# A change to a kernel

A Trainium2 kernel in Tile. Each change is traced through the code before it is run; then its result is given, and at the end why.

## The inputs

From the reference program:

~~~python
D_MODEL = 1024
BATCH = 1
SEQ = 2048
DEPTH = 1
CHUNK = 64
MIX_WIDTH = D_MODEL
RET_WIDTH = MIX_WIDTH // 2
RWKV_WIDTH = MIX_WIDTH - RET_WIDTH
RET_HEADS = 4
RET_HEAD_DIM = RET_WIDTH // RET_HEADS
RWKV_HEAD_DIM = 64
RWKV_HEADS = RWKV_WIDTH // RWKV_HEAD_DIM
DECAY_LORA = 64
AAA_LORA = 64
GATE_LORA = 128
RWKV_COLS = 3 * RWKV_WIDTH + DECAY_LORA + AAA_LORA + GATE_LORA
IN_COLS = 4 * RET_WIDTH + RWKV_COLS
N_GROUPS = 4
EXPERTS_PER_GROUP = 8
N_EXPERTS = N_GROUPS * EXPERTS_PER_GROUP
TOP_K = 2
D_EXPERT = 512
MOE_BLOCK = 128
ROPE_BASE = 10000.0
NORM_EPS = 1e-6
RET_GN_EPS = 1e-5
RWKV_GN_EPS = 64e-5
kernel_name = 'hymba_retnet_rwkv7_hiermoe_block'
_drawn_inputs = setup_inputs
def setup_inputs(seed: int = 0) -> dict:
    key = jax.random.key(seed)
    ks = jax.random.split(key, 24)
    L, D = DEPTH, D_MODEL
    nrm = lambda k, shape, s: jax.random.normal(k, shape, jnp.float32) * s
    return {
        'x': nrm(ks[0], (BATCH, SEQ, D), 1.0),
        'norm1_gain': 1.0 + nrm(ks[1], (L, D), 0.02),
        'w_in': nrm(ks[2], (L, D, IN_COLS), D ** -0.5),
        'ret_gn_gain': 1.0 + nrm(ks[3], (L, RET_WIDTH), 0.02),
        'rwkv_mu': jax.random.uniform(ks[4], (L, RWKV_COLS), jnp.float32),
        'rwkv_w0': nrm(ks[5], (L, RWKV_WIDTH), 0.5) + 0.5,
        'rwkv_w_up': nrm(ks[6], (L, DECAY_LORA, RWKV_WIDTH), 0.5 * DECAY_LORA ** -0.5),
        'rwkv_a0': nrm(ks[7], (L, RWKV_WIDTH), 0.5),
        'rwkv_a_up': nrm(ks[8], (L, AAA_LORA, RWKV_WIDTH), 0.5 * AAA_LORA ** -0.5),
        'rwkv_g_up': nrm(ks[9], (L, GATE_LORA, RWKV_WIDTH), GATE_LORA ** -0.5),
        'rwkv_k_k': 0.85 + nrm(ks[10], (L, RWKV_WIDTH), 0.05),
        'rwkv_k_a': 1.0 + nrm(ks[11], (L, RWKV_WIDTH), 0.05),
        'rwkv_r_k': nrm(ks[12], (L, RWKV_HEADS, RWKV_HEAD_DIM), 0.1),
        'rwkv_gn_gain': 1.0 + nrm(ks[13], (L, RWKV_WIDTH), 0.02),
        'w_out': nrm(ks[14], (L, MIX_WIDTH, D), MIX_WIDTH ** -0.5),
        'norm2_gain': 1.0 + nrm(ks[15], (L, D), 0.02),
        'w_route_group': nrm(ks[16], (L, D, N_GROUPS), D ** -0.5),
        'b_route_group': nrm(ks[17], (L, N_GROUPS), 0.01),
        'w_route_expert': nrm(ks[18], (L, D, N_EXPERTS), D ** -0.5),
        'b_route_expert': nrm(ks[19], (L, N_EXPERTS), 0.01),
        'w_gate': nrm(ks[20], (L, N_EXPERTS, D, D_EXPERT), D ** -0.5),
        'w_up': nrm(ks[21], (L, N_EXPERTS, D, D_EXPERT), D ** -0.5),
        'w_down': nrm(ks[22], (L, N_EXPERTS, D_EXPERT, D), D_EXPERT ** -0.5),
        'final_norm_gain': 1.0 + nrm(ks[23], (D,), 0.02),
    }
def setup_inputs(seed=0):
    import zlib
    import numpy as np
    out = dict(_drawn_inputs(seed))
    spreads = {}
    factors = {'ret_gn_gain': 13.111,
     'rwkv_k_k': 24.046,
     'rwkv_gn_gain': 14.589,
     'b_route_group': 24.42,
     'b_route_expert': 14.198,
     'final_norm_gain': 8.472,
     'norm2_gain': 4.261}
    for name, (base, spread) in spreads.items():
        noise = np.random.default_rng([zlib.crc32(name.encode()), seed]).standard_normal(out[name].shape)
        drawn = base * np.exp(spread * noise) if base else spread * noise
        out[name] = __import__('jax').numpy.asarray(drawn.astype(out[name].dtype))
    for name, factor in factors.items():
        out[name] = (out[name] * factor).astype(out[name].dtype)
    return out
~~~

## The kernel

This version passes the check below. Parts that the changes do not touch are left out, as marked.

~~~python
import math
from contextlib import ExitStack
import numpy as np
import concourse.bass as bass
import concourse.tile as tile
from concourse import mybir
F32 = mybir.dt.float32
F32R = mybir.dt.float32r
BF16 = mybir.dt.bfloat16
I32 = mybir.dt.int32
AF = mybir.ActivationFunctionType
ALU = mybir.AluOpType
AX = mybir.AxisListType
PSUM = bass.MemoryType.PSUM
DRAM = bass.MemoryType.DRAM
S = 2048
TS = 2176
D = 1024
G = 512
NG = S // G
SG = 256
C0 = math.exp(-0.5)
ADL, ADB = (0, 1), 0
PRI, PRW, PRF, PRC, PRO = 2000, 10000, 6000, 10000, 0
PB = (2,) * 6 + (1,) * 4
XPL = (1, 3, 5)
NAH = 0
NFS = 6
FB = (2, 2, 2, 2, 2, 2, 2, 1, 1)
NRAW, NSP = 8, ((4, 0, 0), (4, 0, 0), (4, 0, 0))
SPLITS = ("av ap av vp", "av ap av av", "av ap av vp")
PRP, PRQ, PRN, PRA, PRM, PRT = 2000, 7000, 8, 6, 0, 0
RSC = 128.0 ** -0.5
PC = {"mu": (0, 14), "w0": (14, 4), "a0": (18, 4), "k_k": (22, 4), "k_a": (26, 4), "r_k": (30, 4),
      "gn": (34, 4), "rgn": (38, 4)}
CC = {}
def _const_blob():
    p = np.arange(128)
    parts = []
    def add(name, a):
        a = np.asarray(a, np.float32).reshape(128, -1)
        off = sum(x.shape[1] for x in parts)
        CC[name] = (off, a.shape[1])
        parts.append(a)
    same = (p[:, None] // 64 == p[None, :] // 64).astype(np.float32)
    add("ident", np.eye(128))
    add("blk2", 2.0 * same)
    add("sel2", 2.0 * (np.arange(8)[None, None, :] == 2 * np.arange(4)[None, :, None] + (p // 64)[:, None, None]))
    s, t = p[:, None] % 64, p[None, :] % 64
    add("maskp", np.where(p[None, :] < 64, s < t, s <= t))
    g = 1.0 - np.exp2(-5.0 - np.arange(4, dtype=np.float64))
    lg = np.log(g)
    m, n = p[:, None], p[None, :]
    add("scanm", np.broadcast_to((np.arange(128) % 64 != 0).astype(np.float32)[None], (128, 128)))
    cst = np.ascontiguousarray(np.concatenate(parts, 1))
    parts.clear()
    dm = []
    for h in range(4):
        e = np.exp(lg[h] * np.abs(n - m))
        dm.append(np.where((m // 64) <= (n // 64), e, 0.0) * RSC)
    add("dmask", np.concatenate(dm, 1))
    add("qdec", np.stack([np.exp(lg[h] * (p + 1.0)) * RSC for h in range(4)], 1))
    add("kdec", np.stack([np.exp(lg[h] * (127.0 - p)) for h in range(4)], 1))
    return cst, np.ascontiguousarray(np.concatenate(parts, 1)), [float(x) for x in np.exp(lg * 128.0)]
CST, CSG, G128 = _const_blob()
def _xident():
    xi = np.zeros((4, 32, 8, 32), np.float32)
    for q in range(4):
        for r in range(8):
            xi[q, :, r, 4 * r + q] = 1.0
    return xi.reshape(128, 8, 32)
def _const_blob2():
    p = np.arange(128)
    off, parts = {}, []
    def add(name, a):
        a = np.asarray(a, np.float32)
        off[name] = (sum(x.shape[1] for x in parts), a.shape[1])
        parts.append(a)
    add("ident", np.eye(128))
    add("tris", (p[:, None] < p[None, :]))
    add("ones", np.ones((128, 128)))
    add("tokv", np.arange(16)[None, :] * 128 + p[:, None])
    row = lambda a: np.broadcast_to(np.asarray(a, np.float32)[None], (128, len(a)))
    add("i4", row(np.arange(4)))
    add("i8", row(np.arange(8)))
    add("eoff", row(np.arange(32) * float(TS)))
    return np.ascontiguousarray(np.concatenate(parts, 1)), off
CST2, C2 = _const_blob2()
SPARE = np.tile((S + np.arange(TS) % 128).astype(np.float32).reshape(16, -1), (8, 1))
def _rope_tables():
    half = 64
    inv = np.float32(10000.0) ** (-(np.arange(half, dtype=np.float32)) / np.float32(half))
    inv = (10000.0 ** (-np.arange(half, dtype=np.float64) / half)).astype(np.float32)
    ang = (np.arange(S, dtype=np.float32)[None, :] * inv[:, None]).astype(np.float32)
    c, s = np.cos(ang.astype(np.float64)), np.sin(ang.astype(np.float64))
    return (np.concatenate([c, c], 0).astype(np.float32), np.concatenate([s, -s], 0).astype(np.float32))
def build(tc, A, out, dbg=None, phases=3):
    nc = tc.nc
    V, SC, GP, PE, SY = nc.vector, nc.scalar, nc.gpsimd, nc.tensor, nc.sync
    es = ExitStack()
    dram = es.enter_context(tc.tile_pool(name="dram", bufs=1, space=DRAM))
    pf_d = dram.tile([14, 128, S], F32, name="pf_d")
    mx_d = dram.tile([8, 128, S], F32, name="mx_d")
    h_d = dram.tile([S + 128, D], F32, name="h_d")
    xt_d = dram.tile([S, D], F32, name="xt_d")
    tab_d = dram.tile([32 * TS, 1], F32, name="tab_d")
    tw_d = dram.tile([32 * TS, 1], F32, name="tw_d")
    nl_d = dram.tile([16, 32, 32, 32], F32, name="nl_d")
    xl_d = dram.tile([16, 32, 32, 32], F32, name="xl_d")
    def mk(lab):
        if dbg is not None:
            dbg.setdefault("marks", []).append((lab, int(nc.get_next_instruction_name()[2:])))
    def mm(o, l, r, start=True, stop=True):
        PE.matmul(o, l, r, start=start, stop=stop)
    def rsqrt(pool, v, n, tag):
        y = pool.tile([128, n], F32, name=f"rs_y{n}", tag=f"rsy{n}")
        t = pool.tile([128, n], F32, name=f"rs_t{n}", tag=f"rst{n}")
        hx = pool.tile([128, n], F32, name=f"rs_h{n}", tag=f"rsh{n}")
        V.tensor_scalar(y.bitcast(I32), v.bitcast(I32), 1, None, op0=ALU.arith_shift_right)
        V.tensor_scalar(y.bitcast(I32), y.bitcast(I32), -1.0, float(0x5F3759DF), op0=ALU.mult, op1=ALU.add)
        V.tensor_scalar(hx, v, -0.5, None, op0=ALU.mult)
        for _ in range(3):
            V.tensor_tensor(t, y, y, op=ALU.mult)
            V.tensor_tensor(t, t, hx, op=ALU.mult)
            V.scalar_tensor_tensor(y, t, 1.5, y, op0=ALU.add, op1=ALU.mult)
        return y
    def split_w(hl, raw):
        SC.copy(hl[:, 0], raw)
        V.tensor_tensor(hl[:, 1], raw, hl[:, 0].bitcast(F32), op=ALU.subtract)
    def split_ps(ps, dst_h, dst_l):
        SC.copy(dst_h, ps)
        V.tensor_tensor(dst_l, ps, dst_h.bitcast(F32), op=ALU.subtract)
    rw, ga = ExitStack(), ExitStack()
    def opener(stack, side):
        return lambda n, b, **kw: stack.enter_context(tc.tile_pool(name=n, bufs=b, side=side, reuse_waits="tile", **kw))
    lp, gp = opener(rw, "left"), opener(ga, "right")
    tr, rp, sm, cp = lp("tr", 8), lp("rp", 1), lp("sm", 2), lp("cp", 1)
    pb, pr, py, pz = lp("pb", 2, space=PSUM), lp("pr", 1, space=PSUM), lp("py", 1, space=PSUM), lp("pz", 1, space=PSUM)
    gc, xp, ntp = gp("gc", 1), gp("xp", 1), gp("ntp", 1)
    wh, wr, ev, rk, rc = gp("wh", 3), gp("wr", 4), gp("ev", 3), gp("rk", 2), gp("rc", 4)
    pj, pkb = gp("pj", 2, space=PSUM), gp("pk", 1, space=PSUM)
    if True:
        cst = cp.tile([128, CST.shape[1]], F32, name="cst")
        SY.dma_start(cst, A["cst"])
        csg = gc.tile([128, CSG.shape[1]], F32, name="csg")
        SY.dma_start(csg, A["csg"])
        def cc(n, t=cst):
            o, w = CC[n]
            return t[:, o:o + w]
        ident, blk2, sel2, maskp = cc("ident"), cc("blk2"), cc("sel2"), cc("maskp")
        scanm, dmask, qdec, kdec = cc("scanm"), cc("dmask", csg), cc("qdec", csg), cc("kdec", csg)
        pcol = cp.tile([128, 42], F32, name="pcol")
        SY.dma_start(pcol, A["pcol"])
        def pcl(n, i):
            o, _ = PC[n]
            return pcol[:, o + i:o + i + 1]
        def pcr(n):
            o, w = PC[n]
            return pcol[:, o:o + w]
        pd = cp.tile([128, 14 + 4 * 4], F32, name="pd")
# ... lines 161 to 166 left out
        hrg = cp.tile([128, 4], F32, name="hrg")
        V.tensor_scalar(hrg, pcr("rgn"), 0.5, None, op0=ALU.mult)
        hrk = cp.tile([128, 4], F32, name="hrk")
        V.tensor_scalar(hrk, pcr("r_k"), 0.5, None, op0=ALU.mult)
        lw = cp.tile([128, 2, 512], F32, name="lw")
# ... lines 172 to 174 left out
        g1c = cp.tile([128, 8], F32, name="g1c")
        SY.dma_start(g1c, A["g1c"])
        prevc = cp.tile([128, 14], F32, name="prevc")
        V.memset(prevc, 0.0)
        epsn = cp.tile([128, 1], F32, name="epsn")
        V.memset(epsn, 1e-6)
        sbd = cp.tile([128, 4, 128], F32, name="sbd")
        V.memset(sbd, 0.0)
        srt = gc.tile([128, 4, 128], F32, name="srt")
        V.memset(srt, 0.0)
        inv_ = [cp.tile([128, 4, 2, 128], F32, name=f"inv{i}") for i in range(2)]
        for b_ in inv_:
            GP.memset(b_, 0.0)
        mbd = cp.tile([128, 4, 128], F32, name="mbd")
        GP.memset(mbd, 0.0)
        wbd = cp.tile([128, 4, 128], F32, name="wbd")
        GP.memset(wbd, 0.0)
        def soon():
            return tc.high_priority(offset=PRI)
        def wchunk(src):
            raw = wr.tile([128, 512], F32, name="wraw")
            SY.dma_start(raw, src)
            hl = wh.tile([128, 2, 512], F32R, name="whl")
            with soon():
                SC.copy(hl[:, 0], raw)
                V.tensor_tensor(hl[:, 1], raw, hl[:, 0].bitcast(F32), op=ALU.subtract)
            return hl
        def gemm_fm(i, nT):
            ps = pj.tile([128, 512], F32, name="pj")
            for kh in range(2):
                hl = wchunk(A["win"][i, :, kh * 512:(kh + 1) * 512])
                for k in range(4):
                    wa, wb = (hl[:, z, k * 128:(k + 1) * 128] for z in range(2))
                    n = nT[kh * 4 + k]
                    mm(ps, wa, n[:, 0], kh + k == 0, False)
                    mm(ps, wa, n[:, 1], False, False)
                    mm(ps, wb, n[:, 0], False, kh == 1 and k == 3)
            return ps
        def gemm_v(i, nT):
            ps = [pj.tile([128, 2, 256], F32, name="pj") for _ in range(2)]
# ... lines 215 to 226 left out
        XN = {}
        def norm_a(g):
            ss = sm.tile([128, 4, 2], F32, name="ss1")
            for tt in range(4):
                r0 = g * G + tt * 128
                if g == 0:
                    xr = ntp.tile([128, 2, 512], F32, name=f"nT{tt}")
                    SY.dma_start(xr.rearrange("p z c -> p (z c)"), A["x"][r0:r0 + 128, :])
                for hf in range(2):
                    if g == 0:
                        xt = xr[:, hf]
                    else:
                        xt = ev.tile([128, 512], F32, name="ev")
# ... lines 240 to 242 left out
            for k in range(8):
                xs.append(xp.tile([128, 512], F32, name=f"x{k}"))
                SY.dma_start(xs[k], A["xt"][k * 128:(k + 1) * 128, g * G:(g + 1) * G])
            v = sm.tile([128, 4], F32, name="v1")
# ... lines 247 to 249 left out
        def norm_b(g):
            (xs, rs), nT = XN.pop(g), []
            ps = pj.tile([128, 512], F32, name="pj")
            for tt in range(4):
                mm(ps[:, tt * 128:(tt + 1) * 128], rs[:, tt:tt + 1].to_broadcast([128, 128]), ident, tt == 0, tt == 3)
            rsb = ev.tile([128, 512], F32, name="ev")
            with soon():
                SC.copy(rsb, ps)
            for k in range(8):
                n = ntp.tile([128, 2, 512], F32R, name=f"nT{k}")
# ... lines 260 to 266 left out
        def rwkv_proj(g, nT):
            for ti in (12, 13, 4, 5, 6, 7, 0, 1, 2, 3, 8, 9, 10, 11):
                ps = gemm_fm(12 + ti, nT)
                fo = ev.tile([128, 512], F32, name="ev")
# ... lines 271 to 282 left out
        def head_center(y, nh, hd, eps, sq):
            y3 = y.rearrange("p (h d) -> p h d", h=nh)
            s1 = sm.tile([128, nh], F32, name=f"hs{nh}", tag=f"hs{nh}")
            V.tensor_reduce(s1, y3, axis=AX.X, op=ALU.add)
            V.tensor_scalar(s1, s1, -1.0 / hd, None, op0=ALU.mult)
            GP.tensor_tensor(y3, y3, s1[:, :, None].to_broadcast([128, nh, hd]), op=ALU.add)
            SC.activation(sq, y, AF.Square)
            v1 = sm.tile([128, nh], F32, name=f"hv{nh}", tag=f"hv{nh}")
            V.tensor_reduce(v1, sq.rearrange("p (h d) -> p h d", h=nh), axis=AX.X, op=ALU.add)
            V.tensor_scalar(v1, v1, 1.0 / hd, eps, op0=ALU.mult, op1=ALU.add)
            rs = rsqrt(sm, v1, nh, "hn")
            GP.tensor_tensor(y3, y3, rs[:, :, None].to_broadcast([128, nh, hd]), op=ALU.mult)
        ST, FN = {}, {}
        def rwkv_prep(u):
            t0 = u * 128
            mk(f'prep{u}')
            ar = rp.tile([128, 4, 2, 128], F32, name="ar", bufs=2)
            pt = rp.tile([128, 4, 2, 2, 128], F32, name="pt", bufs=2)
            bkt = rp.tile([128, 2, 512], F32, name="bkt", bufs=2)
            uv = rp.tile([128, 2, 512], F32, name="uv", bufs=2)
            bon = rp.tile([128, 4, 128], F32, name="bon", bufs=3)
            wc = rp.tile([128, 4, 2], F32, name="wc", bufs=2)
            def tmp(tag="tr", **kw):
                return tr.tile([128, 512], F32, name=tag, tag=tag, **kw)
            f3 = lambda x: x.rearrange("p (f t) -> p f t", f=4)
            c8 = lambda x: x.rearrange("p (c t) -> p c t", t=64)
            lo = tr.tile([128, 128], F32, name="lo", bufs=1)
            lg = tr.tile([128, 128], F32, name="lg", bufs=3)
            kt, rt, vt = tmp(), tmp(), tmp()
            SY.dma_start(lo, pf_d[12, :, t0:t0 + 128])
            SY.dma_start(lg, pf_d[13, :, t0:t0 + 128])
            for dst, b in ((kt, 4), (rt, 0), (vt, 8)):
                SY.dma_start(f3(dst), pf_d[b:b + 4, :, t0:t0 + 128].rearrange("f p t -> p f t"))
            psw = pb.tile([128, 4, 128], F32, name="pb")
            for i in range(4):
                mm(psw[:, i], lw[0:64, 0, i * 128:(i + 1) * 128], lo[0:64], i == 0, i == 3)
            psa = pb.tile([128, 4, 128], F32, name="pb")
            for i in range(4):
                mm(psa[:, i], lw[64:128, 0, i * 128:(i + 1) * 128], lo[64:128], i == 0, i == 3)
            sg_, ta, kkr, kk2 = tmp(), tmp(), tmp(), tmp()
            for i in range(4):
                SC.activation(f3(sg_)[:, i], psw[:, i], AF.Tanh, bias=hw0[:, i:i + 1], scale=0.5)
# ... lines 325 to 327 left out
            GP.tensor_scalar(sg_, sg_, 0.5, 0.5, op0=ALU.mult, op1=ALU.add)
            iw, wt = tmp(), sg_
            for i in range(4):
                V.tensor_tensor_scan(f3(iw)[:, i], scanm, f3(sg_)[:, i], 0.0, op0=ALU.mult, op1=ALU.add)
            SC.activation(wt, iw, AF.Exp, scale=-C0)
            SC.activation(iw, iw, AF.Exp, scale=C0)
            pss = pb.tile([128, 8], F32, name="pb")
            for i in range(4):
                mm(pss, f3(kk2)[:, i], sel2[:, i * 8:(i + 1) * 8], i == 0, i == 3)
            inv8 = sm.tile([128, 8], F32, name="inv8")
# ... lines 338 to 340 left out
            psi = pb.tile([128, 4, 128], F32, name="pb")
# ... lines 342 to 349 left out
            bk = tr.tile([128, 8, 128], F32, name="bk", bufs=1)
# ... lines 351 to 363 left out
            psb = pb.tile([128, 4, 128], F32, name="pb")
            mm(psb.rearrange("p f t -> p (f t)"), blk2, rt)
            V.tensor_tensor(bon, psb, f3(vt), op=ALU.mult)
            psv = pb.tile([128, 512], F32, name="pb")
# ... lines 368 to 376 left out
            for i in range(0, 4, 2):
                for h in range(2):
                    hs = slice(h * 64, h * 64 + 64)
                    psp = pb.tile([128, 4, 128], F32, name="pb")
# ... lines 381 to 386 left out
                pst = pb.tile([128, 2, 2, 128], F32, name="pb")
# ... lines 388 to 396 left out
            ln = rp.tile([128, 32, 32], F32, name="ln")
            xl = rp.tile([128, 8, 32], F32, name="xl")
            tm = rp.tile([128, 80], F32, name="tm")
# ... lines 400 to 411 left out
        def rwkv_inv(u):
# ... lines 413 to 416 left out
            t1s = rp.tile([128, 4, 32], F32, name="t1s")
            t2s = rp.tile([128, 4, 32], F32, name="t2s")
# ... lines 419 to 426 left out
            ps = py.tile([128, 3, 4, 32], F32, name="psi")
# ... lines 428 to 439 left out
        def rwkv_chain(u):
# ... lines 441 to 443 left out
            for c in range(2):
                psr = pr.tile([128, 8, 64], F32, name="psr")
# ... lines 446 to 449 left out
                rs_ = rp.tile([128, 4, 64], F32, name="rs_")
# ... lines 451 to 453 left out
                if c == 0:
                    yt = tr.tile([128, 512], F32, name="yt", bufs=2)
                SC.copy(yt[c * 64:c * 64 + 64], psr[64:128].rearrange("p h v -> p (h v)"))
                psu = pz.tile([128, 4, 64], F32, name="psz")
# ... lines 458 to 462 left out
                pss_ = pz.tile([128, 4, 128], F32, name="psz")
# ... lines 464 to 469 left out
                psy = [q.tile([128, 4, 64], F32, name=n)[0:64] for q, n in ((pz, "psz"), (pr, "psr"))]
# ... lines 471 to 477 left out
        def rwkv_fin(u):
# ... lines 479 to 482 left out
            head_center(yt, 8, 64, 64e-5, py.tile([128, 512], F32, name="psi"))
            psn = py.tile([128, 4, 128], F32, name="psi")
# ... lines 485 to 489 left out
            psg = py.tile([128, 4, 128], F32, name="psi")
# ... lines 491 to 494 left out
        VT = {}
        def ret_head(g, h, nT, cs_t, sn_t):
            def rope(ps, nm):
                t1 = rk.tile([128, 512], F32, name=nm)
                t_2 = ev.tile([128, 512], F32, name="ev")
                with soon():
                    V.tensor_tensor(t1, ps, cs_t, op=ALU.mult)
                    V.tensor_tensor(t_2[0:64], ps[64:128], sn_t[64:128], op=ALU.mult)
                    V.tensor_tensor(t_2[64:128], ps[0:64], sn_t[0:64], op=ALU.mult)
                GP.tensor_tensor(t1, t1, t_2, op=ALU.add)
                return t1
            kT = rope(gemm_fm(4 + h, nT), "kT")
            qT = rope(gemm_fm(h, nT), "qT")
            gs = rk.tile([128, 512], F32, name="gs")
# ... lines 509 to 512 left out
            if h % 2 == 0:
                vtm = gc.tile([128, 4, 256], F32, name="vtm")
# ... lines 515 to 523 left out
        def core(g, h, kT, qT, gs, vtm):
# ... lines 525 to 527 left out
            pst = pk.tile([128, 4, 128], F32, name=pkn)
            for b in range(4):
                PE.transpose(pst[:, b], kT[:, b * 128:(b + 1) * 128], ident)
            ktm = rc.tile([128, 4, 128], F32, name="rc")
            SC.activation(ktm, pst, AF.Copy, scale=kdec[:, h:h + 1])
            pss = pk.tile([128, 4, 128], F32, name=pkn)
# ... lines 534 to 536 left out
            sT = rc.tile([128, 4, 128], F32, name="rc")
            V.tensor_tensor(sT, pss, dmask[:, None, h * 128:(h + 1) * 128].to_broadcast([128, 4, 128]), op=ALU.mult)
            psk = pk.tile([128, 4, 128], F32, name=pkn)
            for b in range(4):
                mm(psk[:, b], ktm[:, b], vtm[:, b, vs], b == 0, b == 3)
            sb = rc.tile([128, 4, 128], F32, name="rc")
# ... lines 543 to 546 left out
            psy = pk.tile([128, 512], F32, name=pkn)
# ... lines 548 to 550 left out
            y = rc.tile([128, 512], F32, name="rc")
            SC.activation(y, psy, AF.Copy, scale=qdec[:, h:h + 1])
            psy = pk.tile([128, 512], F32, name=pkn)
# ... lines 554 to 556 left out
            head_center(y, 4, 128, 1e-5, pk.tile([128, 512], F32, name=pkn))
            psn = pk.tile([128, 512], F32, name=pkn)
            for b in range(4):
                PE.transpose(psn[:, b * 128:(b + 1) * 128], y[:, b * 128:(b + 1) * 128], ident)
            mo = rc.tile([128, 512], F32, name="rc")
# ... lines 562 to 564 left out
        for g in range(NG):
# ... lines 566 to 589 left out
            cs_t = gc.tile([128, 512], F32, name="cs_t")
            sn_t = gc.tile([128, 512], F32, name="sn_t")
# ... lines 592 to 599 left out
    p2, wo_ = ExitStack(), ExitStack()
    lp, kp, gp = opener(p2, "left"), opener(p2, "right"), opener(wo_, "right")
    rwp, tpp, accl = lp("rwp", NRAW), lp("tpp", 2, space=PSUM), lp("accl", 3, space=PSUM)
    k2, s2, accr = kp("k2", 1), kp("s2", 2), kp("accr", 3, space=PSUM)
    mrp, wop7, wop, hxp, xhp, mtp = gp("mrp", 2), gp("wop7", 1), gp("wop", 1), gp("hxp", 3), gp("xhp", 2), gp("mtp", 2)
    if True:
        ct = k2.tile([128, CST2.shape[1]], F32, name="ct")
# ... lines 607 to 610 left out
        g2b = k2.tile([128, D], F32, name="g2b")
        SY.dma_start(g2b, A["g2"].broadcast_to([128, D]))
        wrt = k2.tile([128, 8, 36], F32, name="wrt")
        SY.dma_start(wrt, A["wr"])
        brt = k2.tile([128, 36], F32, name="brt")
        SY.dma_start(brt, A["br"].broadcast_to([128, 36]))
        wgt = k2.tile([128, 16, 2], F32, name="wgt")
        base = k2.tile([128, 32], F32, name="base")
        V.tensor_copy(base, eoff)
        g2c = k2.tile([128, 8], F32, name="g2c")
        SY.dma_start(g2c, A["g2c"])
        V.tensor_tensor(wrt, wrt, g2c[:, :, None].to_broadcast([128, 8, 36]), op=ALU.mult)
        fill = hxp.tile([128, 2, TS // 16], F32, name="w4")
# ... lines 624 to 629 left out
        wo = [(wop7 if k == 7 else wop).tile([128, 2, 1024], F32R, name=f"wo{k}") for k in range(8)]
        for k in range(7, -1, -1):
            for hf in range(2):
                raw = mrp.tile([128, 512], F32, name="mraw")
# ... lines 634 to 636 left out
        def w4(t):
            return rwp.tile([128, D], F32, name="raw") if t >= PRN else hxp.tile([128, D], F32, name="w4")
        def tile2(t):
            r0 = t * 128
            mT = []
            for z in range(1, -1, -1):
                raw = mrp.tile([128, 512], F32, name="mraw").rearrange("p (k t) -> p k t", k=4)
                SY.dma_start(raw, mx_d[z * 4:z * 4 + 4, :, r0:r0 + 128].rearrange("k p t -> p k t"))
                m = mtp.tile([128, 2, 4, 128], F32R, name="mT")
# ... lines 646 to 649 left out
            ps = [accr.tile([128, 512], F32, name="acc") for _ in range(2)]
# ... lines 651 to 662 left out
        def post(tiles):
            t0, n = tiles[0][0], len(tiles)
            ss = s2.tile([128, 2, 2], F32, name="ss")[:, 0:n]
            psl = tpp.tile([128, n, 36], F32, name="tp")
            for q, (t, hx) in enumerate(tiles):
                xT = []
                for hf in range(2):
                    ps = accl.tile([128, 4, 128], F32, name="acc") if t >= PRA else tpp.tile([128, 4, 128], F32, name="tp")
                    for k in range(4):
                        PE.transpose(ps[:, k], hx[:, (hf * 4 + k) * 128:(hf * 4 + k + 1) * 128], ident)
                    xT.append(xhp.tile([128, 4, 128], F32, name="xh"))
                    SC.copy(xT[hf], ps)
                for hf in range(2):
                    sq = xhp.tile([128, 512], BF16, name="sq", bufs=1)
# ... lines 677 to 680 left out
            def sm_(nm, *shape, dt=F32, **kw):
                return s2.tile([128, 2, *shape], dt, name=nm, **kw)[:, 0:n]
            def over(x, m):
                return x[:, :, None].to_broadcast([128, n, m])
            def row(x, m):
                return x[:, None, :].to_broadcast([128, n, m])
# ... lines 687 to 689 left out
            rs = rsqrt(s2, v, n, "n2")
            lg = sm_("lg", 36, bufs=1)
            V.tensor_tensor(lg, psl, over(rs, 36), op=ALU.mult)
            V.tensor_tensor(lg, lg, row(brt, 36), op=ALU.add)
            def first(val, m_, iot, nm):
                m = sm_(nm + "m")
                V.tensor_reduce(m, val, axis=AX.X, op=ALU.max)
                eq = sm_(nm + "e", m_)
                V.tensor_tensor(eq, val, over(m, m_), op=ALU.is_equal)
                V.scalar_tensor_tensor(eq, eq, -64.0, row(iot, m_), op0=ALU.mult, op1=ALU.add)
                i = sm_(nm + "i")
                V.tensor_reduce(i, eq, axis=AX.X, op=ALU.min)
                V.tensor_tensor(eq, eq, over(i, m_), op=ALU.is_equal)
                return m, eq
            gl = lg[:, :, 0:4]
            gm, goh = first(gl, 4, i4, "g")
            gob = goh[:, :, :, None].to_broadcast([128, n, 4, 8])
            ie = sm_("ie", 4, 8, bufs=1)
            V.tensor_tensor(ie, lg[:, :, 4:36].rearrange("p n (g j) -> p n g j", g=4), gob, op=ALU.mult)
            ig = sm_("ig", 8)
            V.tensor_reduce(ig, ie.rearrange("p n g j -> p n j g"), axis=AX.X, op=ALU.add)
            m1, oh1 = first(ig, 8, i8, "a")
            ng = sm_("ng", 8)
            V.tensor_scalar(ng, oh1, -1.0, 1.0, op0=ALU.mult, op1=ALU.add)
            V.tensor_tensor(ng, ng, ig, op=ALU.mult)
            V.scalar_tensor_tensor(ng, oh1, -3.0e38, ng, op0=ALU.mult, op1=ALU.add)
            m2, oh2 = first(ng, 8, i8, "b")
            oh = s2.tile([128, 2, 2, 32], F32, name="oh", bufs=1)[:, :, 0:n]
            for j, o in enumerate((oh1, oh2)):
                V.tensor_tensor(oh[:, j].rearrange("p n (g j) -> p n g j", g=4), gob,
                                o[:, :, None, :].to_broadcast([128, n, 4, 8]), op=ALU.mult)
            os_ = sm_("os", 32, bufs=1)
            V.tensor_tensor(os_, oh[:, 0], oh[:, 1], op=ALU.add)
            psc = tpp.tile([128, n + 1, 32], F32, name="tp")
            for q in range(n + 1):
                for i in range(min(q + 1, n)):
                    mm(psc[:, q], tris if i == q else ones, os_[:, i], q == 0, q == n and i == n - 1)
            ps_ = sm_("ps", 32, bufs=1)
            V.tensor_tensor(ps_, psc[:, 0:n], row(base, 32), op=ALU.add)
            V.tensor_tensor(base, base, psc[:, n], op=ALU.add)
            sl = s2.tile([128, 2, 2], F32, name="sl")[:, :, 0:n]
            for j in range(2):
                V.tensor_tensor(oh[:, j], oh[:, j], ps_, op=ALU.mult)
                V.tensor_reduce(sl[:, j], oh[:, j], axis=AX.X, op=ALU.add)
            si = s2.tile([128, 2, 2], I32, name="si")[:, :, 0:n]
            V.tensor_copy(si, sl)
            for q in range(n):
                for j in range(2):
                    GP.indirect_dma_start(out=tab_d, out_offset=bass.IndirectOffsetOnAxis(ap=si[:, j, q:q + 1], axis=0),
                                          in_=tokv[:, t0 + q:t0 + q + 1], in_offset=None)
            ge = sm_("ge", 4)
            V.tensor_tensor(ge, gl, over(gm, 4), op=ALU.subtract)
            SC.activation(ge, ge, AF.Exp)
            gp = sm_("gp")
            V.tensor_reduce(gp, ge, axis=AX.X, op=ALU.add)
            dl = sm_("dl")
            V.tensor_tensor(dl, m2, m1, op=ALU.subtract)
            SC.activation(dl, dl, AF.Exp)
            den = sm_("den")
            V.scalar_tensor_tensor(den, dl, 1.0, gp, op0=ALU.add, op1=ALU.mult)
            V.reciprocal(wgt[:, t0:t0 + n, 0], den)
            V.tensor_tensor(wgt[:, t0:t0 + n, 1], wgt[:, t0:t0 + n, 0], dl, op=ALU.mult)
            for q in range(n):
                for j in range(2):
                    GP.indirect_dma_start(out=tw_d, out_offset=bass.IndirectOffsetOnAxis(ap=si[:, j, q:q + 1], axis=0),
                                          in_=wgt[:, t0 + q, j:j + 1], in_offset=None)
            for q, (t, hx) in enumerate(tiles):
                V.scalar_tensor_tensor(hx, hx, rs[:, q:q + 1], g2b, op0=ALU.mult, op1=ALU.mult)
                SY.dma_start(xt_d[t * 128:(t + 1) * 128, :], hx)
        t, PEND = 0, []
        for n in PB:
            tiles = []
            for _ in range(n):
                mk(f"wout{t}")
                tiles.append((t, tile2(t)))
                t += 1
            PEND.append(tiles)
            if len(PEND) > 1:
                mk(f"post{PEND[0][0][0]}")
                with tc.high_priority(offset=PRP):
                    post(PEND.pop(0))
        ET = mybir.EngineType
        MS = {ET.PE, ET.Activation, ET.DVE, ET.Pool}
        mk("post15")
        first = ExitStack()
        first.enter_context(tc.manual_schedule(engines={ET.DVE}))
        with tc.high_priority(offset=PRP):
            post(PEND.pop(0))
        wo_.close()
        gp = opener(p2, "right")
        hlp = lp("hlp", 11)
        xbp, hdp, htp, yop, xtp, tmp = gp("xbp", 1), gp("hdp", 1), gp("htp", 2), gp("yop", 2), gp("xtp", 2), gp("tmp", 2)
        xbs = [xbp.tile([128 - 64 * i, D], F32, name=f"xb{i}") for i in range(2)]
        hd1 = xbp.tile([64, 512], F32, name="hd1")
        for t in (*xbs, hd1):
            GP.memset(t, 0.0)
        zr = xbp.tile([128, 512], BF16, name="zr")
        GP.memset(zr, 0.0)
        RAW, LD = [], []
        def raw_load(src):
            raw = rwp.tile([128, D], F32, name="raw")
            ld = SY.dma_start(raw.rearrange("p (k c) -> p k c", k=src.shape[1]) if len(src.shape) == 3 else raw, src)
            if LD:
                tc.add_manual_dep(ld.ins, LD.pop().ins.name, mybir.DependencyInfo(
                    mybir.DependencyClass.Sync, mybir.DependencyReason.DATA))
            RAW.append(raw)
        def chunk(hi, lo):
            raw = RAW.pop(0)
            hl = hlp.tile([128, 2, 1024], F32R, name="hl")
            (SC.copy if hi is SC else hi.tensor_copy)(hl[:, 0], raw)
            lo.tensor_tensor(hl[:, 1], raw, hl[:, 0].bitcast(F32), op=ALU.subtract)
            return hl
        SPL = [[(V if a == "v" else SC, GP if b == "p" else V) for a, b in p.split()] for p in SPLITS]
        def stage_src(st):
            e, w = st
            if w < 2:
                src = A["wg" if w == 0 else "wu"][e]
                return [src[c * 256:(c + 1) * 256, :].rearrange("(k p) c -> p k c", p=128) for c in range(4)]
            return [A["wd"][e][c * 128:(c + 1) * 128, :] for c in range(4)]
        stages = [(0, 0), (0, 1)]
        for e in range(1, 32):
            stages += [(e, 0), (e, 1), (e - 1, 2)]
        stages.append((31, 2))
        SRC = [(si, c, s_) for si, st in enumerate(stages) for c, s_ in enumerate(stage_src(st))]
        CH = {si: [] for si in range(len(stages))}
        NL = [0, 0]
        def loads(n):
            while NL[0] < min(n, len(SRC)):
                raw_load(SRC[NL[0]][2])
                NL[0] += 1
        def splits(n, first=False):
            for _ in range(n):
                if NL[1] < len(SRC):
                    si, c, _s = SRC[NL[1]]
                    CH[si].append(chunk(*((SC, V) if first else SPL[stages[si][1]][c])))
                    NL[1] += 1
                    if not first:
                        loads(NL[1] + NRAW)
        loads(NRAW)
        splits(NFS, True)
        first.close()
        mk("tab")
        tb, tw = ([k2.tile([32, 128 - 64 * b], F32, name=f"{n}{b}") for b in range(2)] for n in ("tb", "tw"))
        for x, d in ((tb, tab_d), (tw, tw_d)):
            for b in range(2):
                SY.dma_start(x[b], d.rearrange("(e s) o -> e (s o)", e=32)[:, b * 128:b * 64 + 128])
        def turned(x, dt, nm):
            n, m = x.shape
            ps = tpp.tile([m, n], F32, name="tp")
            PE.transpose(ps, x, ident[0:n, 0:n])
            y = k2.tile([m, n], dt, name=nm)
            V.tensor_copy(y, ps)
            return y
        ti = [turned(tb[b], I32, f"ti{b}") for b in range(2)]
        ws = [turned(tw[b], F32, f"ws{b}") for b in range(2)]
        cnt = k2.tile([1, 4, 32], F32, name="cnt")
        V.tensor_tensor(cnt[:, 0], base[0:1], eoff[0:1], op=ALU.subtract)
        V.tensor_scalar(cnt[:, 1], cnt[:, 0], 128.5, None, op0=ALU.is_gt)
        V.tensor_scalar(cnt[:, 2], cnt[:, 0], 192.5, None, op0=ALU.is_gt)
        V.tensor_copy(cnt[:, 3], cnt[:, 2])
        for j in range(1, 15):
            V.scalar_tensor_tensor(cnt[:, 3], cnt[:, 0], 128.0 * j + 192.5, cnt[:, 3], op0=ALU.is_gt, op1=ALU.add)
        cni = k2.tile([1, 3, 32], I32, name="cni")
        V.tensor_copy(cni, cnt[:, 1:4])
        anyf = k2.tile([1, 1], F32, name="anyf")
        V.tensor_reduce(anyf, cnt[:, 3], axis=AX.X, op=ALU.add)
        anyi = k2.tile([1, 1], I32, name="anyi")
        V.tensor_copy(anyi, anyf)
        ET = mybir.EngineType
        TP, XT, FL = [tpp.tile([128, 512], F32, name="tp") for _ in range(2)], {}, {}
        for p_ in TP:
            V.memset(p_, 0.0)
        def tp():
            TP.reverse()
            return TP[0]
        def flag(eng, e):
            if (eng, e) not in FL:
                FL[eng, e] = eng.value_load(cni[0:1, 0, e:e + 1], min_val=0, max_val=1)
            return FL[eng, e]
        def more(eng, e):
            return tc.Switch({ET.PE if eng is PE else ET.Pool: flag(eng, e)}, n=2)
        def gather(b, e):
            def go():
                return GP.indirect_dma_start(out=xbs[b], out_offset=None, in_=xt_d,
                                             in_offset=bass.IndirectOffsetOnAxis(ap=ti[b][:, e:e + 1], axis=0),
                                             bounds_check=S - 1, oob_is_err=False)
            if b == 0:
                return go()
            for arm in more(GP, e):
                if arm == 1:
                    go()
        def idle(ps):
            mm(ps[:, 0:8], zr[:, 0:128], zr[:, 0:8])
        def turn(e, hf):
            if hf == 0:
                XT[0, e] = xtp.tile([128, 2, 8, 128], F32R, name="xT0", bufs=2)
            xT = XT[0, e]
            ps = tp().rearrange("p (k t) -> p k t", k=4)
            hs = slice(hf * 4, hf * 4 + 4)
            for k in range(4):
                PE.transpose(ps[:, k], xbs[0][:, (hf * 4 + k) * 128:(hf * 4 + k + 1) * 128], ident)
            split_ps(ps, xT[:, 0, hs], xT[:, 1, hs])
        def turn64(src, n, e, nm, pool, **kw):
            xT = pool.tile([128, n, 128], F32R, name=nm, **kw)
            p0 = tp()
            ps = p0.rearrange("p (k t) -> p k t", t=64)[:, 0:n]
            for arm in more(PE, e):
                if arm == 1:
                    for k in range(n):
                        PE.transpose(ps[:, k], src[:, k * 128:(k + 1) * 128], ident[0:64, 0:64])
                else:
                    idle(p0)
            split_ps(ps, xT[:, :, 0:64], xT[:, :, 64:128])
            return xT
        def turn1(e):
            XT[1, e] = turn64(xbs[1], 8, e, "xT1", xtp, bufs=1)
            if e + 1 < 32:
                gather(1, e + 1)
        PS, HT, HD = {}, {}, []
        def pair(ps, lhs, hl, wa_of, nk):
            for k in range(nk):
                wa, wb = wa_of(hl, k)
                if k == 0:
                    mm(ps, lhs[:, k], wa, True, False)
                mm(ps[0:64], lhs[:, k, 0:64], wb, False, False)
                if k:
                    mm(ps, lhs[:, k], wa, False, k == nk - 1)
        def w_in(hl, k):
            return (hl[k // 2][:, z, (k % 2) * 512:(k % 2 + 1) * 512] for z in range(2))
        def w_dn(n):
            return lambda hl, k: (hl[k][:, z, n * 512:(n + 1) * 512] for z in range(2))
        def mms(st, hl, pss, half):
            e, w = st
            n = 4 if w < 2 else 2
            for k in range(half * n, half * n + n):
                first, last = k == 0, k == 2 * n - 1
                if w < 2:
                    wa, wb = w_in(hl, k)
                    xT = XT[0, e]
                    mm(pss[0], xT[:, 0, k], wa, first, False)
                    mm(pss[0], xT[:, 1, k], wa, False, False)
                    mm(pss[0], xT[:, 0, k], wb, False, last)
                else:
                    hT = HT[2 * e]
                    for n_ in range(2):
                        wa, wb = w_dn(n_)(hl, k)
                        mm(pss[n_], hT[:, 0, k], wa, first, False)
                        mm(pss[n_], hT[:, 1, k], wa, False, False)
                        mm(pss[n_], hT[:, 0, k], wb, False, last)
        def mms64(st, hl, pss):
            e, w = st
            if w < 2:
                pair(pss[0], XT[1, e], hl, w_in, 8)
            else:
                for n in range(2):
                    pair(pss[n], HT[2 * e + 1], hl, w_dn(n), 4)
        def rows64(ps, dst, w=None):
            t = tmp.tile([64, 512], F32, name="lo64")
            SC.copy(t, ps[64:128])
            if w is None:
                V.tensor_tensor(dst, ps[0:64], t, op=ALU.add)
            else:
                V.tensor_tensor(t, ps[0:64], t, op=ALU.add)
                SC.activation(dst, t, AF.Copy, scale=w)
        GT = {}
        def gate(i):
            pg = PS.pop((i, 0))[0]
            if i % 2 == 0:
                hd = hdp.tile([128, 512], F32, name="hd0")
                SC.activation(hd, pg, AF.Silu)
            else:
                hd = hd1
                rows64(pg, hd)
                SC.activation(hd, hd, AF.Silu)
            GT[i] = hd
        def hidden(i):
            hd, pu = GT.pop(i), PS.pop((i, 1))[0]
            if i % 2 == 0:
                V.tensor_tensor(hd, hd, pu, op=ALU.mult)
            else:
                up = tmp.tile([64, 512], F32, name="up")
                rows64(pu, up)
                V.tensor_tensor(hd, hd, up, op=ALU.mult)
            HD.append((i, hd))
        def hidden_turn(i, hd):
            if i % 2 == 0:
                ps = tp().rearrange("p (k t) -> p k t", k=4)
                for k in range(4):
                    PE.transpose(ps[:, k], hd[:, k * 128:(k + 1) * 128], ident)
                HT[i] = htp.tile([128, 2, 4, 128], F32R, name="hT0")
                split_ps(ps, HT[i][:, 0], HT[i][:, 1])
            else:
                HT[i] = turn64(hd, 4, i // 2, "hT1", htp)
        def result(i):
            e, b = divmod(i, 2)
            pn = PS.pop((i, 2))
            yo = yop.tile([64 if b else 128, D], F32, name=f"yo{b}")
            for n in range(2):
                o, w = yo[:, n * 512:(n + 1) * 512], ws[b][:, e:e + 1]
                if b:
                    rows64(pn[n], o, w)
                else:
                    SC.activation(o, pn[n], AF.Copy, scale=w)
            ADD.append((SI[0] + ADL[b], b, e, yo))
        def add_result(b, e, yo):
            if b == 0:
                add_rows(yo, ti[0][:, e:e + 1])
            else:
                for arm in more(GP, e):
                    if arm == 1:
                        add_rows(yo, ti[1][:, e:e + 1])
        def add_rows(y, idx):
            GP.indirect_dma_start(out=h_d, out_offset=bass.IndirectOffsetOnAxis(ap=idx, axis=0), in_=y, in_offset=None,
                                  bounds_check=S + 127, compute_op=ALU.add)
        ADD, SI = [], [0]
        def evict(st):
            e, w = st
            for b in range(2):
                i = 2 * e + b
                if w == 0:
                    gate(i)
                if w == 1:
                    hidden(i)
                if w == 2:
                    result(i)
                    HT.pop(i)
        mk("moe")
        g0 = gather(0, 0)
        gather(1, 0)
        LD.append(g0)
        loads(NL[1] + NRAW)
        for hf in range(2):
            turn(0, hf)
        gather(0, 1)
        turn1(0)
        AL, na = [accl.tile([128, 512], F32, name="acc") for _ in range(3)], 0
        for p_ in AL:
            V.memset(p_, 0.0)
        with tc.manual_schedule(engines=MS):
            def adds(si):
                while ADD and ADD[0][0] <= si:
                    add_result(*ADD.pop(0)[1:])
            for si, st in enumerate(stages):
                SI[0] = si
                e, w = st
                if si:
                    evict(stages[si - 1])
                if si == len(stages) - 4:
                    gfb = k2.tile([128, D], F32, name="gfb", tag="g2b")
                    SC.dma_start(gfb, A["gf"].broadcast_to([128, D]))
                hl = CH.pop(si)
                nps = 2 if w == 2 else 1
                PS[(2 * e, w)] = [accr.tile([128, 512], F32, name="acc") for _ in range(nps)]
                PS[(2 * e + 1, w)] = [AL[(na + i) % 3] for i in range(nps)]
                na += nps
                n0, n1, n2 = NSP[w]
                if ADB:
                    adds(si)
                splits(n0)
                if not ADB:
                    adds(si)
                for half in range(2):
                    mms(st, hl, PS[(2 * e, w)], half)
                    if w == 1 and e + 1 < 32:
                        turn(e + 1, half)
                    elif w == 2 and half and e < 30:
                        turn1(e + 2)
                    elif HD:
                        hidden_turn(*HD.pop(0))
                    if si == 2 and half:
                        turn1(1)
                    splits(n1 if half == 0 else n2)
                if w == 1 and e + 2 < 32:
                    gather(0, e + 2)
                pz_ = PS[(2 * e + 1, w)]
                for arm in more(PE, e):
                    if arm == 1:
                        mms64(st, hl, pz_)
                    else:
                        for p_ in pz_:
                            idle(p_)
            evict(stages[-1])
            adds(len(stages) + 9)
        mk("over")
        nov = nc.values_load(anyi[0:1, 0:1], min_val=0, max_val=32)
        with tc.If(nov > 0):
            with tc.For_i(0, 32, 1) as e:
                nb = nc.values_load(cni[0:1, 2, bass.ds(e, 1)], min_val=0, max_val=15)
                with tc.For_i(0, nb, 1) as j:
                    tc_ = s2.tile([128, 2], F32, name="tc_")
                    for z, d in enumerate((tab_d, tw_d)):
                        SY.dma_start(tc_[:, z:z + 1], d[bass.ds(e * TS + j * 128 + 192, 128), :])
                    to = s2.tile([128, 1], I32, name="to")
                    V.tensor_copy(to, tc_[:, 0:1])
                    xb = xbs[0]
                    GP.indirect_dma_start(out=xb, out_offset=None, in_=xt_d,
                                          in_offset=bass.IndirectOffsetOnAxis(ap=to, axis=0),
                                          bounds_check=S - 1, oob_is_err=False)
                    xT = xtp.tile([128, 8, 128], F32, name="xT1", bufs=1)
                    for hf in range(2):
                        ps = tp().rearrange("p (k t) -> p k t", k=4)
                        for k in range(4):
                            PE.transpose(ps[:, k], xb[:, (hf * 4 + k) * 128:(hf * 4 + k + 1) * 128], ident)
                        V.tensor_copy(xT[:, hf * 4:hf * 4 + 4], ps)
                    pgu = [accr.tile([128, 512], F32, name="acc") for _ in range(2)]
                    for m, wn in enumerate(("wg", "wu")):
                        for k in range(8):
                            w = xtp.tile([128, 2, 8, 128], F32, name="xT0").rearrange("p z k t -> p (z k t)")[:, 0:512]
                            SY.dma_start(w, A[wn][bass.ds(e, 1), k * 128:(k + 1) * 128, :].rearrange("o p c -> (o p) c"))
                            mm(pgu[m], xT[:, k], w, k == 0, k == 7)
                    hd = hdp.tile([128, 512], F32, name="hd0")
                    SC.activation(hd, pgu[0], AF.Silu)
                    V.tensor_tensor(hd, hd, pgu[1], op=ALU.mult)
                    ps = tp().rearrange("p (k t) -> p k t", k=4)
                    for k in range(4):
                        PE.transpose(ps[:, k], hd[:, k * 128:(k + 1) * 128], ident)
                    hT = htp.tile([128, 4, 128], F32, name="hT1")
                    V.tensor_copy(hT, ps)
                    py_ = AL[0:2]
                    for k in range(4):
                        w = xtp.tile([128, 2, 8, 128], F32, name="xT0").rearrange("p z k t -> p (z k t)")[:, 0:D]
                        SY.dma_start(w, A["wd"][bass.ds(e, 1), k * 128:(k + 1) * 128, :].rearrange("o p c -> (o p) c"))
                        for n in range(2):
                            mm(py_[n], hT[:, k], w[:, n * 512:(n + 1) * 512], k == 0, k == 3)
                    yo = yop.tile([128, D], F32, name="yo0")
                    for n in range(2):
                        V.tensor_scalar(yo[:, n * 512:(n + 1) * 512], py_[n], tc_[:, 1:2], None, op0=ALU.mult)
                    add_rows(yo, to)
        mk("fin")
        t0 = 0
        for NB in FB:
            ss = s2.tile([128, NB], F32, name=f"ssf{NB}")
            HF = []
            for i in range(NB):
                t = t0 + i
                ht = hlp.tile([128, 2, D], F32, name="hl")
                HF.append(ht[:, 0])
                SY.dma_start(HF[i], h_d[t * 128:(t + 1) * 128, :])
                SC.activation(ht[:, 1], HF[i], AF.Square, accum_out=ss[:, i:i + 1])
            V.tensor_scalar(ss, ss, 1.0 / D, 1e-6, op0=ALU.mult, op1=ALU.add)
            rs = rsqrt(s2, ss, NB, "nf")
            for i in range(NB):
                t = t0 + i
# ... lines 1133 to 1162 left out
def kernel(**inputs):
# ... lines 1164 to 1168 left out
    for name, a in prepare(inputs).items():
        arrays[f"in_{name}_dram"] = a
        aps[name] = nc.dram_tensor(f"in_{name}_dram", a.shape, mybir.dt.from_np(a.dtype), kind="ExternalInput").ap()
    out = nc.dram_tensor("out_0_dram", (S, D), F32, kind="ExternalOutput").ap()
# ... lines 1173 to 1177 left out
~~~

## The check

Each version is built for the chip and then run in the instruction-level simulator with its race detector on. The run must end, and the outputs must be finite and agree with the reference within bounds. A version can fail by a data race, a semaphore race, a deadlock, NaN or inf, wrong values, a read of memory that it has not written, or a refusal by the build. The simulator fills memory that was never written with NaN and refuses most reads of bytes that still belong to an earlier tile. Tile gives a tile its slot at its first write; tiles of one tag take their slots in the order in which the code first writes them, while other ready work may be reordered; a deadlock over slots is found when the kernel is built.

## Change 1, to the kernel above

~~~diff
--- before.py
+++ after.py
@@ -20,7 +20,7 @@
 NG = S // G
 SG = 256
 C0 = math.exp(-0.5)
-ADL, ADB = (0, 1), 0
+ADL, ADB, NXS = (0, 1), 0, 2
 PRI, PRW, PRF, PRC, PRO = 2000, 10000, 6000, 10000, 0
 PB = (2,) * 6 + (1,) * 4
 XPL = (1, 3, 5)
@@ -1043,6 +1043,7 @@
                 PS[(2 * e + 1, w)] = [AL[(na + i) % 3] for i in range(nps)]
                 na += nps
                 n0, n1, n2 = NSP[w]
+                n0 += si < NXS
                 if ADB:
                     adds(si)
                 splits(n0)
~~~

### Trace

1. Hunk 1 adds the constant `NXS = 2` beside `ADL, ADB`. Hunk 2 adds `n0 += si < NXS`, so `splits(n0)` makes 5 chunks instead of 4 in stages 0 and 1. It touches pool `hlp` (tag "hl", 11 slots), pool `rwp` (tag "raw", 8 slots), the lists `RAW`, `CH`, `NL`, and the ACT/DVE/Pool order inside `manual_schedule(engines=MS)`. Shapes and PSUM tags are unchanged.

2. Is the operand legal? `si < NXS` is a Python bool, so 4 + True = 5 feeds `range(n)`. `NXS` is a module-level name set before `build` runs. This closes.

3. Does the raw ring still match? Before the stage loop, `splits(NFS, True)` consumed 6 of 8 raws and `loads(NL[1] + NRAW)` brought the loads to 14. Each later split pops one raw and then loads to `NL[1] + 8`. At stage 0 the five splits take chunks 6..10 and the loads reach 19. `RAW` is never empty and each load reuses a slot whose chunk has been emitted. The ring closes.

4. Do chunks land under the right stage? `CH[si].append(...)` uses the index stored in `SRC`, and each stage's four chunks exist before `CH.pop(si)`. Being further ahead keeps this true. At the end, `if NL[1] < len(SRC)` stops the splits. This closes.

5. Count of live "hl" tiles. The original had 6 + 4(si+1) chunks made at stage si with 4si retired, so 10 live out of 11. Changed: stage 0 has 6 + 5 = 11 made, 11 live, which still fits. Stage 1 has 16 made and 4 retired, so 12 are wanted. From there on the total is 4si + 12, so 12 live in every stage against `hlp = lp("hlp", 11)`. The last split of each stage needs a slot freed by the current stage.

6. When does the current stage free a chunk? `mms(st, hl, ...)` reads it, and so does `mms64(st, hl, pz_)` at the stage's end: `pair` runs over all k for `w_in`, touching all four chunks. The read sits in one arm of the Switch, but the release must cover it. So the first release comes after the final PE block of the stage.

7. Stage 1, st (0,1): the splits are chunks 11..15. Chunk 15 is (1,1) c=3, "av", so ACT makes the first write. It needs one of chunks 4..7, hence `mms64` of stage 1. Does PE need ACT or DVE work queued behind that copy before then? PE runs `mms`, `turn(1,0)`, `turn(1,1)`, then `mms64`. The two turns take both `TP` banks, whose earlier readers (`turn(0,1)` and `turn1(0)`) precede the loop. `mms64` reads `XT[1,0]`, made before the loop. The eviction `evict(stages[0])` comes before the splits. Stage 1 therefore only stalls and completes.

8. Stage 2, st (1,0): the splits are chunks 16..19. Chunks 16..18 take slots retired by stage 1. Chunk 19 is stage 4, (0,2), c=3, "vp", so `V.tensor_copy(hl[:, 0], raw)` is its first write. Live then are chunks 8..18, all 11 slots, and the earliest release is chunks 8..11 after `mms64` of stage 2.

9. What must precede that `mms64`? `if si == 2 and half: turn1(1)` makes `XT[1, 1]`, which `pair(pss[0], XT[1, e], hl, w_in, 8)` reads with e = 1. Its `split_ps` includes `V.tensor_tensor(dst_l, ps, ...)`, emitted after `splits(n0)`. DVE is listed in `MS`, so its code order is kept, and the Trainium skill describes the DVE queue as strict FIFO. The subtraction therefore sits behind chunk 19's copy.

10. Cycle: chunk 19's copy on DVE waits for `mms64` of stage 2; that waits for `XT[1,1]`; that waits for the DVE subtraction behind the copy. A second loop agrees: `hidden_turn` is called twice in stage 2 and uses both `TP` banks, so `turn1(1)` reuses the first bank, whose `split_ps` is also behind the copy.

11. Could another slot free it? Chunks 12..18 belong to stages 3 and 4, later on PE. Could the Switch's idle arm help? The slot wait is placed at build time and `mms64` is in the block either way. Neither breaks the cycle.

12. Forecast: raw loads and indexing hold, stage 1 merely stalls, and stage 2 closes a slot cycle between DVE and PE on any input. No race or wrong value is met before it, and the build should find the cycle over slots.

Verdict before the run: it deadlocks (chance of passing: 4 in 100).

### Result

The version deadlocked.

~~~text
DeadlockException: Deadlock detected!
Tile hl_16029 (needed by I-16030, InstTensorCopy from kernel.py::799) is waiting for a slot of tag 'hl' (without tag= or offset=, a tile's tag is its name) of pool 'hlp' (bufs=11); all of that tag's slots are held by hl_15860, hl_15865, hl_15870, hl_15924, hl_15929, hl_15934, hl_15939, hl_15944, hl_16014, hl_16019, hl_16024.
Tile raw_16032 (needed by I-16033, InstDMACopy from kernel.py::791) is waiting for a slot of tag 'raw' (without tag= or offset=, a tile's tag is its name) of pool 'rwp' (bufs=8); all of that tag's slots are held by raw_15927, raw_15932, raw_15937, raw_15942, raw_15947, raw_16017, raw_16022, raw_16027.
If the tiles on a line above must be live at the same time, raise bufs= for their tag or give some of them another tag.
  line 1174, in kernel: with _tile.TileContext(nc, schedule_with_timeline_sim=True) as tc:
~~~

## Trying a fix

Steps 5 and 8 to 10 found this: `hl_16029` is chunk 19, the eleven holders are chunks 8 to 18, and `raw_16032` queues behind it. `n0 += si < NXS` adds one chunk too many. Starting from five keeps both extras within 11 slots; a twelfth costs 8 KiB per partition.

~~~diff
--- before.py
+++ after.py
@@ -26,5 +26,5 @@
 XPL = (1, 3, 5)
 NAH = 0
-NFS = 6
+NFS = 5
 FB = (2, 2, 2, 2, 2, 2, 2, 1, 1)
 NRAW, NSP = 8, ((4, 0, 0), (4, 0, 0), (4, 0, 0))
~~~

Chunks made become 10, 15, 19 and so on, so at most 11 are live from stage 1 on. Each stage's last split now reuses a slot that the previous stage's `mms64` frees, and that work depends only on earlier code. Raw loads still run eight ahead. The risk is that no slot is spare, and that chunk 5 now takes the ACT and Pool split in stage 0; neither makes a visible cycle. Chance of passing: 91 in 100.

The patched version passed the check.

The run confirms that the build orders the patched version and the check passes; it was not run on a chip. The patch cures the fault: stages 0 and 1 keep five splits. It gives up one split before the loop, so the look-ahead grows by one chunk, not two. "Each stage's last split" is too wide: stage 0 takes fresh slots and stage 95 splits nothing.

## Why change 1 failed

A tile's slot is given at its first write, and under `manual_schedule(engines=MS)` chunk 19's first write holds its place in DVE's code order. A slot wait there is safe only if the release needs nothing emitted later on that queue. Before the change, every slot that a chunk reused came from a stage whose PE work already stood earlier in the code, and one slot was spare.

On a chip. The build stops while the instructions are being ordered, so no program exists and nothing reaches a chip.

The trace in hindsight. The forecast was right. Steps 8 to 10 decided it. Step 7's doubt is settled too: hl_15944 is chunk 15 and holds a slot, so stage 1 did get past its stall.

Step 5 is false in "12 live in every stage". There are 96 stages and 384 chunks, so 12 are wanted in stages 1 to 93, then 8 in stage 94 and 4 in stage 95. Its last sentence, on the last split of each stage, also holds only in stages 1 to 93. Its "10 live" for the original likewise holds only up to stage 93. Step 3's "`RAW` is never empty" holds only at each pop; after chunk 383 it is empty. None of this touches the cause. Step 6 took it that the Switch holds the chunks to its end; the message does not print which instruction would release them. The patched version wants at most 11 slots and passes with none spare.

To carry over. When a change runs a prefetch further ahead inside a fixed engine order, count made minus retired tiles stage by stage against `bufs`. If the count exceeds it, check whether the stage that would free a slot needs work queued behind the waiting write on the same engine.
